# A change to a kernel

A Trainium2 kernel in Tile. Each change is traced through the code before it is run; then its result is given, and at the end why.

## The reference

~~~python
import jax, jax.numpy as jnp
from jax import lax
import numpy as np
D_MODEL = 1024
BATCH = 1
SEQ = 1024
DEPTH = 1
CHUNK = 64
HG_HEADS = 8
HG_DK = 64
HG_DV = 64
HG_WIDTH = HG_HEADS * HG_DK
CONV_WIDTH = 512
CONV_K = 3
N_BRANCH = 2
PEER_HEADS = 8
PEER_NKEYS = 128
PEER_N = PEER_NKEYS * PEER_NKEYS
PEER_QDIM = 256
PEER_HALF = PEER_QDIM // 2
PEER_TOPK = 16
PEER_BLOCK = 128
EPS = 1e-6
IN_SPLITS = [HG_WIDTH] * 4 + [CONV_WIDTH] * 3 + [N_BRANCH * D_MODEL]
IN_COLS = sum(IN_SPLITS)
kernel_name = "hybrid_hgrn2_shortconv_peer_block"
def rmsnorm(x, g):
    xf = x.astype(jnp.float32)
    y = xf * lax.rsqrt(jnp.mean(xf * xf, axis=-1, keepdims=True) + EPS)
    return (y * g.astype(jnp.float32)).astype(x.dtype)
def hgrn2_chunkwise(q, k, log_f, v):
    b_, s_, h_, dk = q.shape
    dv = v.shape[-1]
    nc = s_ // CHUNK
    def to_chunks(t):
        return t.astype(jnp.float32).reshape(b_, nc, CHUNK, h_, t.shape[-1]).transpose(1, 0, 3, 2, 4)
    qc, kc, fc, vc = to_chunks(q), to_chunks(k), to_chunks(log_f), to_chunks(v)
    causal = jnp.tril(jnp.ones((CHUNK, CHUNK), dtype=bool))
    def step(state, inp):
        q_, k_, lf, v_ = inp
        b = jnp.cumsum(lf, axis=-2)
        b_last = b[..., -1:, :]
        o_inter = jnp.einsum('bhtd,bhde->bhte', q_ * jnp.exp(b), state)
        rel = jnp.where(causal[:, :, None], b[..., :, None, :] - b[..., None, :, :], -jnp.inf)
        scores = jnp.einsum('bhtd,bhsd,bhtsd->bhts', q_, k_, jnp.exp(rel))
        o = o_inter + jnp.einsum('bhts,bhse->bhte', scores, v_)
        new_state = (jnp.exp(b_last[..., 0, :])[..., None] * state
                     + jnp.einsum('bhsd,bhse->bhde', k_ * jnp.exp(b_last - b), v_))
        return new_state, o
    s0 = jnp.zeros((b_, h_, dk, dv), jnp.float32)
    _, o = lax.scan(step, s0, (qc, kc, fc, vc))
    return o.transpose(1, 0, 3, 2, 4).reshape(b_, s_, h_, dv)
def causal_depthwise_conv(u, w):
    c = u.shape[-1]
    return lax.conv_general_dilated(
        u, w[:, None, :].astype(u.dtype), window_strides=(1,), padding=[(CONV_K - 1, 0)],
        dimension_numbers=('NWC', 'WIO', 'NWC'), feature_group_count=c)
def peer_ffn(h, w_query, keys1, keys2, expert_u, expert_v):
    b_, s_, d = h.shape
    t = b_ * s_
    hf = h.reshape(t, d)
    q = (hf @ w_query).reshape(t, PEER_HEADS, 2, PEER_HALF)
    s1 = jnp.einsum('thc,hnc->thn', q[:, :, 0], keys1)
    s2 = jnp.einsum('thc,hnc->thn', q[:, :, 1], keys2)
    v1, i1 = lax.top_k(s1, PEER_TOPK)
    v2, i2 = lax.top_k(s2, PEER_TOPK)
    cand_s = (v1[..., :, None] + v2[..., None, :]).reshape(t, PEER_HEADS, PEER_TOPK * PEER_TOPK)
    cand_i = (i1[..., :, None] * PEER_NKEYS + i2[..., None, :]).reshape(t, PEER_HEADS, PEER_TOPK * PEER_TOPK)
    top_s, top_pos = lax.top_k(cand_s, PEER_TOPK)
    idx = jnp.take_along_axis(cand_i, top_pos, axis=-1)
    gate = jax.nn.softmax(top_s.astype(jnp.float32), axis=-1).astype(h.dtype)
    nb = t // PEER_BLOCK
    def block(args):
        hb, ib, gb = args
        act = jax.nn.gelu(jnp.einsum('thkd,td->thk', expert_u[ib], hb), approximate=False)
        return jnp.einsum('thk,thkd->td', gb * act, expert_v[ib])
    out = lax.map(block, (hf.reshape(nb, PEER_BLOCK, d),
                          idx.reshape(nb, PEER_BLOCK, PEER_HEADS, PEER_TOPK),
                          gate.reshape(nb, PEER_BLOCK, PEER_HEADS, PEER_TOPK)))
    return out.reshape(b_, s_, d)
def setup_inputs(seed: int = 0) -> dict:
    key = jax.random.key(seed)
    ks = jax.random.split(key, 18)
    f32 = jnp.float32
    nrm = lambda k, shape, scale: jax.random.normal(k, shape, f32) * scale
    gain = lambda k, shape: 1.0 + 0.02 * jax.random.normal(k, shape, f32)
    return {
        "x": jax.random.normal(ks[0], (BATCH, SEQ, D_MODEL), f32),
        "norm_mix_g": gain(ks[1], (DEPTH, D_MODEL)),
        "w_in": nrm(ks[2], (DEPTH, D_MODEL, IN_COLS), D_MODEL ** -0.5),
        "hg_lb_logits": nrm(ks[3], (DEPTH + 1, HG_WIDTH), 0.1),
        "hg_out_norm_g": gain(ks[4], (DEPTH, HG_WIDTH)),
        "conv_w": nrm(ks[5], (DEPTH, CONV_K, CONV_WIDTH), CONV_K ** -0.5),
        "w_branch_hg": nrm(ks[6], (DEPTH, HG_WIDTH, D_MODEL), HG_WIDTH ** -0.5),
        "w_branch_conv": nrm(ks[7], (DEPTH, CONV_WIDTH, D_MODEL), CONV_WIDTH ** -0.5),
        "w_out": nrm(ks[8], (DEPTH, D_MODEL, D_MODEL), D_MODEL ** -0.5),
        "norm_ffn_g": gain(ks[9], (DEPTH, D_MODEL)),
        "peer_w_query": nrm(ks[10], (DEPTH, D_MODEL, PEER_HEADS * PEER_QDIM), D_MODEL ** -0.5),
        "peer_keys1": nrm(ks[11], (DEPTH, PEER_HEADS, PEER_NKEYS, PEER_HALF), PEER_HALF ** -0.5),
        "peer_keys2": nrm(ks[12], (DEPTH, PEER_HEADS, PEER_NKEYS, PEER_HALF), PEER_HALF ** -0.5),
        "peer_u": nrm(ks[13], (DEPTH, PEER_N, D_MODEL), D_MODEL ** -0.5),
        "peer_v": nrm(ks[14], (DEPTH, PEER_N, D_MODEL), PEER_HEADS ** -0.5),
        "norm_final_g": gain(ks[15], (D_MODEL,)),
    }
def reference(x, norm_mix_g, w_in, hg_lb_logits, hg_out_norm_g, conv_w, w_branch_hg,
              w_branch_conv, w_out, norm_ffn_g, peer_w_query, peer_keys1, peer_keys2,
              peer_u, peer_v, norm_final_g):
    b_, s_, _ = x.shape
    lb_all = jnp.cumsum(jax.nn.softmax(hg_lb_logits.astype(jnp.float32), axis=0), axis=0)
    split_at = list(np.cumsum(IN_SPLITS)[:-1])
    for l in range(DEPTH):
        h = rmsnorm(x, norm_mix_g[l])
        proj = h @ w_in[l]
        hq, hf, hi, hg, cb, cc, ch, gates = jnp.split(proj, split_at, axis=-1)
        lb = lb_all[l]
        q = jax.nn.silu(hq.astype(jnp.float32)) * (HG_DK ** -0.5)
        sig = jax.nn.sigmoid(hf.astype(jnp.float32))
        forget = lb + (1.0 - lb) * sig
        k = 1.0 - forget
        log_f = jnp.log(forget)
        rs = lambda t: t.reshape(b_, s_, HG_HEADS, -1)
        o = hgrn2_chunkwise(rs(q), rs(k), rs(log_f), rs(hi))
        o = o * lax.rsqrt(jnp.mean(o * o, axis=-1, keepdims=True) + EPS)
        o = o * hg_out_norm_g[l].astype(jnp.float32).reshape(HG_HEADS, HG_DV)
        y_a = (o.reshape(b_, s_, HG_WIDTH) * jax.nn.silu(hg.astype(jnp.float32))).astype(x.dtype)
        y_b = cb * causal_depthwise_conv(cc * ch, conv_w[l])
        g_a, g_b = jnp.split(jax.nn.sigmoid(gates), 2, axis=-1)
        merged = g_a * (y_a @ w_branch_hg[l]) + g_b * (y_b @ w_branch_conv[l])
        x = x + merged @ w_out[l]
        x = x + peer_ffn(rmsnorm(x, norm_ffn_g[l]), peer_w_query[l], peer_keys1[l],
                         peer_keys2[l], peer_u[l], peer_v[l])
    return rmsnorm(x, norm_final_g)
_drawn_inputs = setup_inputs
def setup_inputs(seed=0):
    import zlib
    import numpy as np
    out = dict(_drawn_inputs(seed))
    spreads = {}
    factors = {'hg_lb_logits': 4.449,
     'hg_out_norm_g': 11.979,
     'norm_final_g': 23.435,
     'norm_ffn_g': 10.985}
    for name, (base, spread) in spreads.items():
        noise = np.random.default_rng([zlib.crc32(name.encode()), seed]).standard_normal(out[name].shape)
        drawn = base * np.exp(spread * noise) if base else spread * noise
        out[name] = __import__('jax').numpy.asarray(drawn.astype(out[name].dtype))
    for name, factor in factors.items():
        out[name] = (out[name] * factor).astype(out[name].dtype)
    return out
~~~

## The kernel

This version passes the check below. Parts that the changes do not touch are left out, as marked.

~~~python
import contextlib
import types
import numpy as np
import concourse.bacc as bacc
import concourse.bass as bass
import concourse.tile as tile
from concourse import mybir
from concourse.bass_utils import run_bass_kernel_spmd
F32 = mybir.dt.float32
F32R = mybir.dt.float32r
BF16 = mybir.dt.bfloat16
F16 = mybir.dt.float16
I32 = mybir.dt.int32
U32 = mybir.dt.uint32
AF = mybir.ActivationFunctionType
ALU = mybir.AluOpType
AX = mybir.AxisListType
PSUM = bass.MemoryType.PSUM
DRAM = bass.MemoryType.DRAM
P = 128
D = 1024
KK = D // P
TOKENS = 1024
GROUP = 256
CHUNK = 64
HALF = CHUNK // 2
PAIRS = 4
HEADS = 8
TOPK = 16
PICKS = HEADS * TOPK
NKEYS = 128
LEVELS = (32, 16, 8, 4, 2, 1)
EPS = 1e-6
RSQRT_MAGIC = 1597463007.0
BQ, BF, BG, BCB, BCC, BCH, BGA, BGB = 0, 4, 12, 16, 20, 24, 28, 36
NB = [TOPK // (a + 1) for a in range(TOPK)]
OFF = np.concatenate([[0], np.cumsum(NB)[:-1]]).astype(int).tolist()
NCAND = int(sum(NB))
ITEM = {F32: 4, F32R: 4, U32: 4, I32: 4, F16: 2, BF16: 2}
ALWAYS = {"z": (112, 163.5), "g": (300, 325)}
MIXER = {"w": (0, 24), "h0": (24, 32), "h1": (32, 40), "yy": (40, 48), "y": (48, 80), "o": (80, 88), "a": (200, 224.75)}
EXPERTS = {"v": (0, 24), "raw": (24, 32), "s1": (32, 40), "s0": (40, 48), "ht": (48, 80), "e0": (80, 88),
           "e1": (216, 224), "ph": (200, 216)}
TB = 32
DENSE = range(2, 6)
BY_ROW = (0, 1, 6, 7)
IN_PSUM = 3
RUSH = 5.4
ROWS_AT_ONCE = 4
T_REC, T_GATES, T_W, T_POST, T_FRONT, T_PICK = 92.0, 6.4, 55.0, 92.0, 170.0, 10.89
T_SOON, T_ROWS, ROW_STEP = 300.0, 1e4, 7.5
FROM = 2
T_GB, T_FIRST = 27, 40.0
ROW_STEPS, T_DENSE = 290, 1330.0
LEV, GRAM, STATE, MERGE, NORM, PICK, SPREAD, OUT = 11.55, 1.944, 0.864, 4.752, 3.24, 31.25, 1.296, 3.24
def zipped(a, b, every):
    n = 0
    for _ in a:
        yield
        n += 1
        if n % every == 0:
            next(b, None)
            yield
    run_all(b)
def chain(*gens):
    for g in gens:
        yield from g
def run_all(g):
    for _ in g:
        pass
def halves(ap, ln):
    r = ap.rearrange(f"p {'j ' * (len(ap.shape) - 2)}(a two l) -> p {'j ' * (len(ap.shape) - 2)}a two l", two=2, l=ln)
    return r[..., 0, :], r[..., 1, :]
def vector_time(ins):
    n = max(int(np.prod([c for _, c in list(x.ap)[1:]])) for x in (*ins.ins, *ins.outs) if hasattr(x, "ap"))
    return .06 + n / 960
def tensor_time(ins):
    n = int(np.prod([c for _, c in list(ins.outs[0].ap)[1:]]))
    return max(n, 64) * (4 if ins.ins[0].dtype == F32 else 1) / 2400
class Ring:
    def __init__(self, layer, at):
        self.layer, self.at, self.i = layer, list(at), 0
    def take(self, dims, dtype=F32):
        self.i += 1
        return self.layer.view(self.at[(self.i - 1) % len(self.at)], dims, dtype)
    def more(self, at):
        j = self.i % len(self.at)
        self.at, self.i = [*at, *self.at[j:], *self.at[:j]], 0
class Layer:
    def __init__(self, tc, a, out):
        self.tc, self.nc, self.a, self.out = tc, tc.nc, a, out
        self.idx, self.gate, self.pt = {}, {}, {}
        self.clock, self.live = 0, []
        self.mixed = self.merged = self.posted = self.picked = -1
        self.row_steps, self.stop = 0, False
    def view(self, kb, dims, dtype=F32):
        n = int(np.prod(dims)) * ITEM[dtype]
        region, (lo, hi) = next((r, b) for r, b in self.regions.items() if b[0] <= kb < b[1])
        at = round((kb - lo) * 256)
        assert n % 4 == 0 and at + n // 4 <= (hi - lo) * 256, (kb, dims)
        v = self.mem[region][:, at:at + n // 4]
        if dtype is not F32:
            v = v.bitcast(dtype)
        if len(dims) == 1:
            return v
        names = "abcd"[:len(dims)]
        return v.rearrange(f"p ({' '.join(names)}) -> p {' '.join(names)}", **dict(zip(names, dims)))
    def ring(self, kb, size, n=1):
        return Ring(self, kb if isinstance(kb, (list, tuple)) else [kb + size * j for j in range(n)])
    @contextlib.contextmanager
    def fresh(self, name, side="left"):
        with self.tc.tile_pool(name="mem_" + name, bufs=1, side=side) as self.pools[name]:
            self.region(name)
            yield
    def region(self, name):
        lo, hi = self.regions[name]
        self.mem[name] = self.pools[name].tile([P, round((hi - lo) * 256)], F32, tag="mem_" + name, name="mem_" + name)
    def place(self):
        r, M = self.ring, types.SimpleNamespace()
        M.h, M.big = (24, 32), (112, 128)
        M.y, M.yh = 40, 44
        M.xs, M.gmix_kb = r(200, 4, 2), 208
        M.f0, M.f1, M.fu = r(212, 1), r(213, 1), r(214, 1.125)
        M.lev = r(48, 8, 2)
        M.t0, M.t1, M.qs, M.k, M.b, M.hgs = (r(64 + i, 1) for i in range(6))
        M.kb, M.sc = r(70, .5, 2), r(71, .5, 2)
        M.sq, M.hr = r(72, 1), r(73, 1)
        M.v_kb, M.gm, M.u = 74, r(76, 2), r(78, 1.125)
        M.gffn_kb, M.ms, M.xr = 216, r(152, 1, 2), r(144, 2, 2)
        M.s, M.qt, M.kr = r(144, 1, 4), r(148, 1, 2), r(162, .5, 2)
        M.pt_kb = 154
        M.stage, M.ix_kb = r(200, 16), 163
        M.o, M.q = r((80, 84, 220), 4), r((56, 60), 4)
        return M
    def place_picks(self, q):
        r, M, at = self.ring, types.SimpleNamespace(), self.M.big[q]
        M.top_kb, M.topi_kb = at, at + 2
        M.pr, M.fi, M.ci = r(at + 4, 3.25), r(at + 4, 1), r(at + 7.25, 1.625)
        M.cv, M.eq, M.tvp = r(at + 8.875, 1.625), r(at + 8.875, 1.625), r(at + 10.5, .5, 2)
        M.gt, M.pf, M.xf = r(at + 11.5, .5), r(at + 12, .5), r(at + 12.5, .5)
        M.xu, M.i12 = r(at + 13, 1), r(at + 14, 1)
        return M
    def place_dense(self):
        r, M = self.ring, types.SimpleNamespace()
        M.wide = (48, 64)
        M.vhl, M.ph = r(0, 8, 3), r(200, 2, 8)
        M.whi, M.wlo, M.whi_more, M.wlo_more = r(40, 2, 2), r(44, 2, 2), (32, 34), (36, 38)
        M.xe = M.vraw = r(112, 4, 2)
        M.acc_kb = 120
        M.wt, M.ga, M.wraw = r(144, 8, 2), r((124, 126, 160), 2), r(24, 4, 2)
        M.rows = (80, 84, 216, 220)
        return M
    def ps(self):
        return self.psum.tile([P, 512], F32, tag="ps", name="ps")
    def rsqrt(self, out, ms, n):
        v = self.nc.vector
        y = self.small.tile([P, n], F32, tag="rs_y", name="rs_y")
        t = self.small.tile([P, n], F32, tag="rs_t", name="rs_t")
        v.tensor_scalar(y.bitcast(I32), ms.bitcast(I32), -0.5, RSQRT_MAGIC, op0=ALU.mult, op1=ALU.add)
        for i in range(3):
            v.scalar_tensor_tensor(t, y, -0.5, ms, op0=ALU.mult, op1=ALU.mult)
            v.tensor_tensor(t, t, y, op=ALU.mult)
            v.scalar_tensor_tensor(out if i == 2 else y, t, 1.5, y, op0=ALU.add, op1=ALU.mult)
    def rstd(self, xs):
        nc, n = self.nc, len(xs)
        ms = self.small.tile([P, n], F32, tag="ms", name="ms")
        r = self.small.tile([P, n], F32, tag="rstd", name="rstd")
        junk = self.small.tile([P, D], F32, tag="rest", name="junk", bufs=1)
        for i, x in enumerate(xs):
            nc.scalar.activation(junk, x, AF.Square, accum_out=ms[:, i:i + 1])
        nc.vector.tensor_scalar(ms, ms, 1.0 / D, EPS, op0=ALU.mult, op1=ALU.add)
        self.rsqrt(r, ms, n)
        return [r[:, i:i + 1] for i in range(n)]
    def split(self, hi, lo, src):
        self.nc.scalar.activation(hi, src, AF.Copy)
        self.nc.vector.tensor_tensor(lo, src, hi.bitcast(F32), op=ALU.subtract)
    def block(self, src, dims):
        raw = self.wraw.take(dims)
        self.nc.sync.dma_start(raw, src)
        return raw
    def whole(self, w, act, k, n):
        ps = self.ps()[:, :n]
        for kk in range(k):
            self.nc.tensor.matmul(ps, w[:, kk, :], act[:, kk, :], start=kk == 0, stop=kk == k - 1)
        return ps
    def transpose_whole(self, dst, src, t):
        for q in range(2):
            ps = self.ps()
            for j in range(4):
                kk = 4 * q + j
                self.nc.tensor.transpose(ps[:, j * P:(j + 1) * P], src[:, kk * P:(kk + 1) * P], self.ident)
            self.nc.scalar.copy(dst[:, 4 * q:4 * q + 4, t * P:(t + 1) * P], ps.rearrange("p (k t) -> p k t", k=4))
    def weights(self, src, dims):
        rows, cols = dims
        raw, step = self.wraw.take(dims), 512 // cols
        self.nc.sync.dma_start(raw, src)
        w = []
        for i in range(0, rows, step):
            hi, lo = self.whi.take([step, cols], F32R), self.wlo.take([step, cols], F32R)
            self.split(hi, lo, raw[:, i:i + step, :])
            w += [(hi[:, j, :], lo[:, j, :]) for j in range(step)]
        return w
    def mm3(self, ps, lhs, rhs, first, last, **kw):
        (lh, ll), (rh, rl) = lhs, rhs
        mm = self.nc.tensor.matmul
        mm(ps, lh, rh, start=first, stop=False, **kw)
        mm(ps, lh, rl, start=False, stop=False, **kw)
        mm(ps, ll, rh, start=False, stop=last, **kw)
    def proj(self, w, act, k, n):
        ps, mm = self.ps()[:, :n], self.nc.tensor.matmul
        for kk in range(k):
            for part in range(2):
                mm(ps, w[kk][0], act[part][:, kk, :], start=kk == part == 0, stop=False)
            if kk % ROWS_AT_ONCE == ROWS_AT_ONCE - 1:
                for j in range(kk - ROWS_AT_ONCE + 1, kk + 1):
                    mm(ps, w[j][1], act[0][:, j, :], start=False, stop=j == k - 1)
        return ps
    def transpose_split(self, dst, src, t):
        for q in range(2):
            ps = self.ps()
            for j in range(4):
                kk = 4 * q + j
                self.nc.tensor.transpose(ps[:, j * P:(j + 1) * P], src[:, kk * P:(kk + 1) * P], self.ident)
            v = ps.rearrange("p (k t) -> p k t", k=4)
            sl = (slice(None), slice(4 * q, 4 * q + 4), slice(t * P, (t + 1) * P))
            self.split(dst[0][sl], dst[1][sl], v)
    def build(self):
        tc = self.tc
        nt = TOKENS // P
        with (
            tc.tile_pool(name="const", bufs=1) as self.const,
            tc.tile_pool(name="small", bufs=2) as self.small,
            tc.tile_pool(name="picks", bufs=1) as self.picks,
            tc.tile_pool(name="mem_z", bufs=1) as pool_z,
            tc.tile_pool(name="mem_g", bufs=1) as pool_g,
            tc.tile_pool(name="dram", bufs=1, space=DRAM) as self.dram,
            tc.tile_pool(name="psum", bufs=8, space=PSUM) as self.psum,
        ):
# ... lines 239 to 242 left out
            self.x2d = [self.dram.tile([P, D], F32, tag=f"x2d{t}", name=f"x2d{t}") for t in range(nt)]
            self.h2d = [self.dram.tile([P, D], F32, tag=f"h2d{t}", name=f"h2d{t}") for t in range(nt)]
            self.schedule()
    def schedule(self):
        nd, last = len(DENSE) * P, self.place_dense()
        self.wd = self.dram.tile([nd // TB, P, NKEYS, TB], F32, tag="wd", name="wd")
        self.wraw = self.ring(0, 4, 6)
        self.M = M = self.place()
        self.rows = self.ring(300, 4, 4)
        rows = self.gather(BY_ROW)
        with contextlib.ExitStack() as parts:
            for name in ("w", "h0", "h1", "yy", "y", "o"):
                parts.enter_context(self.fresh(name))
            parts.enter_context(self.fresh("a", side="right"))
            self.gmix, self.gffn = self.view(M.gmix_kb, [D]), self.view(M.gffn_kb, [D])
            self.nc.sync.dma_start(self.gmix, self.a["norm_mix_g"].broadcast_to([P, D]))
            G = [types.SimpleNamespace(no=g, n0=GROUP * g, q=g % 2, ready=False, conv=False) for g in range(TOKENS // GROUP)]
            run_all(self.front(G[0], self.first_norm(G[0])))
            self.nc.sync.dma_start(self.gffn, self.a["norm_ffn_g"].broadcast_to([P, D]))
            for g in G:
                must = [(self.recurrence(g), T_REC), (self.gates_b(g), T_GB), (self.gates_a(g), T_GATES)]
                more = []
                if g.no:
                    must.append((self.post(G[g.no - 1]), T_SOON if g.no == 1 else T_POST))
                    more.append((self.picks_of(G[g.no - 1]), T_PICK))
                if g.no + 1 < len(G):
                    nxt = G[g.no + 1]
                    more.append((self.front(nxt, list(self.first_norm(nxt))), T_FRONT if g.no else T_FIRST))
                if g.no == 1:
                    more.append((self.paced(rows), T_ROWS))
                if g.no == FROM:
                    M.lev = self.ring(48, 8)
                    more.append((self.all_gates(DENSE, G[3]), T_W))
                self.together(must, more)
            self.together([(self.post(G[3]), T_POST)], [], True)
        self.regions = ALWAYS | EXPERTS
        with contextlib.ExitStack() as parts:
            for name in ("v", "raw", "s1", "s0", "ht", "e0"):
                parts.enter_context(self.fresh(name))
            for name in ("e1", "ph"):
                parts.enter_context(self.fresh(name, side="right"))
            self.whi, self.wlo, self.wraw = last.whi, last.wlo, last.wraw
            self.rows.more(last.rows)
            self.interleave(zipped(self.dense(last, DENSE[0] * P, nd), self.picks_of(G[3]), 4), rows)
            run_all(rows)
    def paced(self, rows):
        while 0 not in self.idx:
            yield 1
        while not self.stop:
            last = next(i for i in reversed(self.traced()) if i.engine == mybir.EngineType.DVE)
            with self.tc.issue_after(last):
                next(rows)
            self.row_steps += 1
            yield ROW_STEP
    def traced(self):
        return self.nc.cur_bb.bb.instructions
    def together(self, must, more, to_end=False):
        for x in self.live:
            if x.total < T_ROWS:
                x.total = RUSH * x.total
        new = [types.SimpleNamespace(g=g, total=total, done=0, wake=0) for g, total in (*must, *more)]
        self.live += new
        must = [x for x in self.live if x.total < T_ROWS] if to_end else new[:len(must)]
        while any(x in must for x in self.live):
            ready = [x for x in self.live if x.wake <= self.clock]
            if not ready:
                self.clock = min(x.wake for x in self.live)
                continue
            x = min(ready, key=lambda x: x.done / x.total)
            at = len(self.traced())
            pause = next(x.g, "end")
            pe = sum(tensor_time(i) for i in self.traced()[at:] if i.engine == mybir.EngineType.PE)
            self.clock += pe
            x.done += pe + .2
            x.wake = self.clock
            if pause == "end":
                self.live = [y for y in self.live if y is not x]
            else:
                x.wake = self.clock + (pause or 0)
    def interleave(self, main, rows):
        done = 0.0
        at = len(self.traced())
        left, all_pe = ROW_STEPS - self.row_steps, T_DENSE
        m = 0
        for _ in main:
            new = self.traced()[at:]
            at += len(new)
            done += sum(tensor_time(i) for i in new if i.engine == mybir.EngineType.PE)
            mine = [i for i in new if i.engine == mybir.EngineType.DVE]
            due = int(left * done / all_pe) - m
            if due > 0 and mine:
                with self.tc.issue_after(mine[-1]):
                    for _ in range(due):
                        next(rows, None)
                        m += 1
                at = len(self.traced())
    def constants(self):
        nc, a, c = self.nc, self.a, self.const
        def load(name, shape):
            t = c.tile(shape, F32, tag="c_" + name, name="c_" + name)
            nc.sync.dma_start(t, a[name])
            return t
# ... lines 345 to 347 left out
        self.keep = c.tile([P, GROUP], BF16, tag="keep", name="keep")
# ... lines 349 to 351 left out
        self.iota_x = c.tile([P, NCAND], F16, tag="iota_x", name="iota_x")
# ... lines 353 to 357 left out
        self.eps = c.tile([P, 1], F32, tag="eps", name="eps")
        nc.vector.memset(self.eps, EPS)
        m = c.tile([P, PAIRS], F32, tag="lb_m", name="lb_m")
        e = c.tile([P, PAIRS, 2], F32, tag="lb_e", name="lb_e")
        s = c.tile([P, PAIRS], F32, tag="lb_s", name="lb_s")
        self.lb = c.tile([P, PAIRS], F32, tag="lb", name="lb")
        self.oml = c.tile([P, PAIRS], F32, tag="oml", name="oml")
# ... lines 365 to 369 left out
        nc.vector.tensor_tensor(self.lb, e[:, :, 0], s, op=ALU.mult)
        nc.vector.tensor_scalar(self.oml, self.lb, -1.0, 1.0, op0=ALU.mult, op1=ALU.add)
        self.carry = c.tile([P, 4, 2], F32, tag="carry", name="carry")
        nc.vector.memset(self.carry, 0.0)
        self.state = []
        for p in range(PAIRS):
            two = [c.tile([P, P], F32, tag=f"st{p}{i}", name=f"st{p}{i}") for i in range(2)]
            for s_ in two:
                nc.vector.memset(s_, 0.0)
            self.state.append(two)
    def first_norm(self, G):
        nc, a, M = self.nc, self.a, self.M
        xs = [M.xs.take([D]) for _ in range(2)]
        for t, x in enumerate(xs):
            nc.sync.dma_start(x, a["x"][G.n0 + t * P:G.n0 + (t + 1) * P, :])
        for x, r in zip(xs, self.rstd(xs)):
            nc.vector.scalar_tensor_tensor(x, x, r, self.gmix, op0=ALU.mult, op1=ALU.mult)
            yield x
    def front(self, G, xs):
        nc, M, n = self.nc, self.M, GROUP
        G.ready = G.conv = False
        while G.no > 1 and self.posted < G.no - 2:
            yield 1
        G.h = h = self.view(M.h[G.q], [KK, n])
        G.y = y = self.view(M.y, [4, n])
        for t, x in enumerate(xs):
            self.transpose_whole(h, x, t)
            yield
        G.ready = True
        while self.mixed < G.no - 1:
            yield 1
        for j in range(4):
            cc = self.whole(self.w_in(BCC + j), h, KK, n)
            ccs = M.f0.take([n])
            nc.scalar.copy(ccs, cc[:, :n])
            ch = self.whole(self.w_in(BCH + j), h, KK, n)
            u = M.fu.take([n + 2])
            nc.vector.tensor_copy(u[:, 0:2], self.carry[:, j, :])
            nc.vector.tensor_tensor(u[:, 2:], ccs, ch[:, :n], op=ALU.mult)
            nc.vector.tensor_copy(self.carry[:, j, :], u[:, n:n + 2])
            yield
            cb = self.whole(self.w_in(BCB + j), h, KK, n)
            s = M.f1.take([n])
            nc.scalar.activation(s, u[:, 0:n], AF.Copy, scale=self.convw[:, j, 0:1])
            for i in (1, 2):
                nc.vector.scalar_tensor_tensor(s, u[:, i:i + n], self.convw[:, j, i:i + 1], s,
                                               op0=ALU.mult, op1=ALU.add)
            nc.vector.tensor_tensor(y[:, j, :], s, cb[:, :n], op=ALU.mult)
            yield
        G.conv = True
    def w_in(self, blk):
        return self.block(self.a["w_in"][blk], [KK, P])
    def gates_b(self, G):
        nc, M, n = self.nc, self.M, GROUP
        while self.picked < G.no - 2 or not G.conv:
            yield 1
        G.mb = self.view(M.big[G.q], [KK, n])
        for c in range(8):
            gp = self.whole(self.w_in(BGB + c), G.h, KK, n)
            sg = M.u.take([n])
            nc.scalar.activation(sg, gp[:, :n], AF.Sigmoid)
            m = self.whole(self.block(self.a["w_conv"][c], [4, P]), G.y, 4, n)
            nc.vector.tensor_tensor(G.mb[:, c, :], sg, m[:, :n], op=ALU.mult)
            yield
        self.mixed = G.no
    def gates_a(self, G):
        nc, n = self.nc, GROUP
        while self.picked < G.no - 2:
            yield 1
        G.sga = self.view(self.M.big[G.q] + 8, [KK, n])
        for c in range(8):
            gp = self.whole(self.w_in(BGA + c), G.h, KK, n)
            nc.scalar.activation(G.sga[:, c, :], gp[:, :n], AF.Sigmoid)
            yield
    def recurrence(self, G):
        nc, M, n, w = self.nc, self.M, GROUP, self.w_in
        while not G.ready:
            yield 1
        h = G.h
        G.yh = y = self.view(M.yh, [4, n])
        nt = n // P
        v = self.view(M.v_kb, [nt, 2 * P])
        for p in range(PAIRS):
            fp = self.whole(w(BF + p), h, KK, n)
            k, b, fg = M.k.take([n]), M.b.take([n]), M.t1.take([n])
            nc.scalar.activation(fg, fp[:, :n], AF.Sigmoid)
            nc.vector.tensor_scalar(fg, fg, self.oml[:, p:p + 1], self.lb[:, p:p + 1], op0=ALU.mult, op1=ALU.add)
            nc.vector.tensor_scalar(k, fg, -1.0, 1.0, op0=ALU.mult, op1=ALU.add)
            nc.scalar.activation(fg, fg, AF.Ln)
            nc.vector.tensor_tensor_scan(b, self.keep[:, :n], fg, 0.0, op0=ALU.mult, op1=ALU.add)
            yield
            qp = self.whole(w(BQ + p), h, KK, n)
            sg = M.t0.take([n])
            nc.scalar.activation(sg, qp[:, :n], AF.Sigmoid)
            qs = M.qs.take([n])
            nc.vector.scalar_tensor_tensor(qs, qp[:, :n], 0.125, sg, op0=ALU.mult, op1=ALU.mult)
            yield
            lv, el = self.decays(qs, k, b)
            since = self.clock
            gp = self.whole(w(BG + p), h, KK, n)
            hgs = M.hgs.take([n])
            nc.scalar.activation(hgs, gp[:, :n], AF.Sigmoid)
            nc.vector.tensor_tensor(hgs, hgs, gp[:, :n], op=ALU.mult)
            yield
            if p % 2 == 0:
                vps = [self.ps() for _ in range(nt)]
                for kh in range(2):
                    wv = self.block(self.a["w_v"][p // 2, kh], [4, 2 * P])
                    for t in range(nt):
                        tk = slice(t * P, (t + 1) * P)
                        for i in range(4):
                            kk = 4 * kh + i
                            nc.tensor.matmul(vps[t][:, :2 * P], h[:, kk, tk], wv[:, i, :],
                                             start=kk == 0, stop=kk == KK - 1)
                    yield
                for t in range(nt):
                    nc.scalar.copy(v[:, t, :], vps[t][:, :2 * P])
            yield max(since + LEV - self.clock, 0)
            while self.merged < G.no - 1:
                yield 1
            yield from self.chunks(p, lv, el, qs, k, v[:, :, (p % 2) * P:(p % 2) * P + P], hgs, y)
    def post(self, G):
        nc, a, M, n = self.nc, self.a, self.M, GROUP
        nt, n0 = n // P, G.n0
        mg = self.view(M.h[G.q], [KK, n])
        for c in range(8):
            m = self.whole(self.block(a["w_hg"][c], [4, P]), G.yh, 4, n)
            s = M.ms.take([n])
            nc.vector.tensor_tensor(s, G.sga[:, c, :], m[:, :n], op=ALU.mult)
            nc.gpsimd.tensor_tensor(mg[:, c, :], s, G.mb[:, c, :], op=ALU.add)
            yield
        self.merged = G.no
        yield MERGE
        x2 = self.view(M.big[G.q], [nt, D])
        for half in range(2):
            pst = [self.ps() for _ in range(nt)]
            cols = slice(512 * half, 512 * half + 512)
            for q in range(2):
                for kh in range(2):
                    wo = self.block(a["w_out"][2 * half + q, kh], [4, 2 * P])
                    for t in range(nt):
                        tk = slice(t * P, (t + 1) * P)
                        for i in range(4):
# ... lines 513 to 515 left out
                    yield
            for t in range(nt):
                xr = M.xr.take([512])
                nc.sync.dma_start(xr, a["x"][n0 + t * P:n0 + (t + 1) * P, cols])
                nc.vector.tensor_tensor(x2[:, t, cols], pst[t], xr, op=ALU.add)
            yield
        h2 = self.view(M.big[G.q] + 8, [nt, D])
        ht = self.view(M.h[G.q], [KK, n])
        for t, r in enumerate(self.rstd([x2[:, t, :] for t in range(nt)])):
            nc.sync.dma_start(self.x2d[n0 // P + t], x2[:, t, :])
            nc.vector.scalar_tensor_tensor(h2[:, t, :], x2[:, t, :], r, self.gffn, op0=ALU.mult, op1=ALU.mult)
            nc.sync.dma_start(self.h2d[n0 // P + t], h2[:, t, :])
        yield NORM
        for t in range(nt):
            self.transpose_whole(ht, h2[:, t, :], t)
            yield
        G.mem = mem = self.place_picks(G.q)
        G.top = top = self.view(mem.top_kb, [nt, 2 * HEADS, TOPK])
        G.topi = topi = self.view(mem.topi_kb, [nt, 2 * HEADS, TOPK], U32)
        todo = []
        def scores(c, qt):
            kr = M.kr.take([NKEYS])
            nc.sync.dma_start(kr, a["keys"][c])
            sp = self.ps()
            for t in range(nt):
                tk = slice(t * P, (t + 1) * P)
                nc.tensor.matmul(sp[:, tk], qt[:, tk], kr, start=True, stop=True)
            s = M.s.take([n])
            nc.scalar.copy(s, sp[:, :n])
            todo.extend((top[:, t, c, :], topi[:, t, c, :], s[:, t * P:(t + 1) * P]) for t in range(nt))
            if len(todo) == 8:
                self.top16(todo)
                todo.clear()
        last = None
        for c in range(2 * HEADS):
            qp = self.whole(self.block(a["w_query"][c], [KK, P]), ht, KK, n)
            qt = M.qt.take([n])
            nc.scalar.copy(qt, qp[:, :n])
            if last:
                scores(*last)
            last = c, qt
            yield
        scores(*last)
        self.posted = G.no
    def picks_of(self, G):
        while self.posted < G.no:
            yield 1
        for t in range(GROUP // P):
            yield from self.pick(G.n0 // P + t, G.top[:, t], G.topi[:, t], G.mem)
        self.picked = G.no
    def decays(self, qs, k, b):
        nc, m = self.nc, GROUP
        lv = self.M.lev.take([8, m])
        for li, ln in enumerate(LEVELS):
            b0, b1 = halves(b, ln)
            e0, e1 = halves(lv[:, li, :], ln)
            mid = b0[:, :, ln - 1:ln].broadcast_to([P, m // (2 * ln), ln])
            nc.gpsimd.tensor_tensor(e0, mid, b0, op=ALU.subtract)
            nc.gpsimd.tensor_tensor(e1, b1, mid, op=ALU.subtract)
        bc = b.rearrange("p (c l) -> p c l", l=CHUNK)
        ec = lv[:, 6, :].rearrange("p (c l) -> p c l", l=CHUNK)
        nc.gpsimd.tensor_tensor(ec, bc[:, :, CHUNK - 1:CHUNK].broadcast_to([P, m // CHUNK, CHUNK]), bc,
                                op=ALU.subtract)
        nc.scalar.activation(lv[:, 0:7, :], lv[:, 0:7, :], AF.Exp)
        nc.scalar.activation(lv[:, 7, :], b, AF.Exp)
        el = self.small.tile([P, m // CHUNK], F32, tag="el", name="el")
        nc.scalar.activation(el, bc[:, :, CHUNK - 1], AF.Exp)
        for li, ln in enumerate(LEVELS):
            e0, e1 = halves(lv[:, li, :], ln)
            k0, _ = halves(k, ln)
            _, q1 = halves(qs, ln)
            nc.vector.tensor_tensor(e0, e0, k0, op=ALU.mult)
            nc.vector.tensor_tensor(e1, e1, q1, op=ALU.mult)
        nc.vector.tensor_tensor(lv[:, 6, :], lv[:, 6, :], k, op=ALU.mult)
        nc.vector.tensor_tensor(lv[:, 7, :], lv[:, 7, :], qs, op=ALU.mult)
        return lv, el
    def chunks(self, p, lv, el, qs, k, v, hgs, y):
        nc, M, m = self.nc, self.M, GROUP
        ops = [self.ps(), self.ps()]
        for t in range(m // P):
            gps = []
            for j in range(2):
                hd = slice(CHUNK * j, CHUNK * j + CHUNK)
                gp = self.ps()
                gps.append(gp)
                for c in range(2):
                    cols = slice(t * P + c * CHUNK, t * P + c * CHUNK + CHUNK)
                    rows = slice(CHUNK * c, CHUNK * c + CHUNK)
                    for li, ln in enumerate(LEVELS):
                        _, q1 = halves(lv[hd, li, cols], ln)
                        nc.tensor.matmul(gp[rows, li * HALF:(li + 1) * HALF].rearrange("p (a l) -> p a l", l=ln),
                                         lv[hd, li, cols], q1, start=True, stop=True, skip_group_check=True)
                    nc.tensor.matmul(gp[rows, 6 * HALF:8 * HALF], k[hd, cols], qs[hd, cols],
                                     start=True, stop=True, skip_group_check=True)
            kt = self.ps()
            nc.tensor.transpose(kt[:, :P], lv[:, 6, t * P:(t + 1) * P], self.ident)
            kb = M.kb.take([P])
            nc.scalar.copy(kb, kt[:, :P])
            gm, sc = M.gm.take([2, 4 * CHUNK]), M.sc.take([2, CHUNK])
            for j, gp in enumerate(gps):
                nc.vector.tensor_tensor(gm[:, j, :], gp[:, :4 * CHUNK], self.masks, op=ALU.mult)
            for li, ln in enumerate(LEVELS):
                s0, s1 = halves(sc, ln)
                before = halves(gm[:, :, 6 * HALF:], ln)
                part = gm[:, :, li * HALF:(li + 1) * HALF].rearrange("p j (a l) -> p j a l", l=ln)
                if li == 0:
                    nc.scalar.copy(s0, before[0])
                nc.vector.tensor_tensor(s1, s1 if li else before[1], part, op=ALU.add)
            yield GRAM
            for c in range(2):
# ... lines 626 to 628 left out
                o = ops[c][:, t * CHUNK:(t + 1) * CHUNK]
                nc.tensor.matmul(o, s_old, lv[:, 7, cols], start=True, stop=False, skip_group_check=True)
                kv = self.ps()
                for j in range(2):
                    hd = slice(CHUNK * j, CHUNK * j + CHUNK)
                    nc.tensor.matmul(o[hd, :], v[rows, t, hd], sc[rows, j, :], start=False, stop=True,
                                     skip_group_check=True)
                    nc.tensor.matmul(kv[hd, :CHUNK], kb[rows, hd], v[rows, t, hd], start=True, stop=True,
                                     skip_group_check=True)
                last = t * (P // CHUNK) + c
                for j in range(2):
                    hd = slice(CHUNK * j, CHUNK * j + CHUNK)
                    nc.vector.scalar_tensor_tensor(s_new[hd, hd], s_old[hd, hd], el[hd, last:last + 1],
                                                   kv[hd, :CHUNK], op0=ALU.mult, op1=ALU.add)
                self.state[p].reverse()
# ... lines 644 to 650 left out
        mp = self.ps()
        nc.tensor.matmul(mp[:, :m], self.headmean, sq, start=True, stop=True)
        r, t_ = M.hr.take([m]), M.sq.take([m])
        nc.scalar.activation(r, mp[:, :m], AF.Ln, bias=self.eps)
# ... lines 655 to 664 left out
    def top16(self, rows):
        v = self.nc.vector
        width = rows[0][2].shape[-1]
        rest = self.small.tile([P, D], F32, tag="rest", name="rest", bufs=1)
        rest = rest.rearrange("p (i n) -> p i n", i=8)[:, :, :width]
        for val, _, src in rows:
            v.max(val[:, 0:8], src)
        for i, (val, _, src) in enumerate(rows):
            v.match_replace(rest[:, i, :], val[:, 0:8], src, -3.4028234e38)
        for i, (val, _, _) in enumerate(rows):
            v.max(val[:, 8:16], rest[:, i, :])
        for val, pos, src in rows:
            v.max_index(pos[:, 0:8], val[:, 0:8], src)
        for i, (val, pos, _) in enumerate(rows):
            v.max_index(pos[:, 8:16], val[:, 8:16], rest[:, i, :])
    def pick(self, tile_no, top, topi, mem):
# ... lines 681 to 688 left out
        for dst, src in ((cv, v1), (ci, i1)):
            for a_ in range(9):
                wd = NB[a_] if a_ < 8 else 8
                first = src[:, 0, :, a_:a_ + (1 if a_ < 8 else 8)]
                second = src[:, 1, :, 0:NB[a_]]
                if a_ < 8:
                    first = first.broadcast_to([P, HEADS, wd])
                else:
                    second = second.broadcast_to([P, HEADS, wd])
                nc.vector.tensor_tensor(dst[:, :, OFF[a_]:OFF[a_] + wd], first, second, op=ALU.add)
# ... lines 699 to 702 left out
        if for_gather:
            gate = self.picks.tile([P, HEADS, TOPK], F32, tag=f"gate{tile_no}", name="gate")
        else:
            gate = mem.gt.take([HEADS, TOPK])
        nc.vector.tensor_tensor(gate, tv, tv[:, :, 0:1].broadcast_to([P, HEADS, TOPK]), op=ALU.subtract)
        nc.scalar.activation(tv, gate, AF.Exp)
        sm = self.small.tile([P, HEADS], F32, tag="sm", name="sm")
# ... lines 710 to 725 left out
        if for_gather:
            idx = self.picks.tile([P, PICKS], U32, tag=f"idx{tile_no}", name="idx")
# ... lines 728 to 736 left out
        ps = self.ps()
        for i, src in enumerate((i12[:, 1], i12[:, 0], gate)):
            self.tc.keep_in_program_order(nc.tensor.transpose(ps[:, i * P:(i + 1) * P], src, self.ident))
        pt = self.view(self.M.pt_kb + 2 * DENSE.index(tile_no), [2, P, 2, 2], F16)
        keys, gates = pt[:, 0], pt[:, 1]
        for i in range(2):
# ... lines 743 to 748 left out
    def gather(self, tiles):
        nc, a = self.nc, self.a
        BLK = 32
# ... lines 752 to 754 left out
        def fetch(table, t, k):
            r = self.rows.take([D])
            nc.gpsimd.indirect_dma_start(out=r, out_offset=None, in_=a[table],
                                         in_offset=bass.IndirectOffsetOnAxis(ap=self.idx[t][:, k:k + 1], axis=0))
            return r
        def begin(t):
            h2 = self.view(316, [D])
            nc.sync.dma_start(h2, self.h2d[t])
            st[t] = [h2, None, wts.take([PICKS])]
        def finish(t):
            _, acc, _ = st.pop(t)
            gain = self.rows.take([D])
            nc.sync.dma_start(gain, a["norm_final_g"].broadcast_to([P, D]))
            self.last_norm(acc, gain, t)
# ... lines 769 to 800 left out
    def last_norm(self, x, gain, t):
        nc = self.nc
        r, = self.rstd([x])
        nc.vector.scalar_tensor_tensor(x, x, r, gain, op0=ALU.mult, op1=ALU.mult)
        nc.sync.dma_start(self.out[t * P:(t + 1) * P, :], x)
    def all_gates(self, tiles, last):
        nc, M = self.nc, self.M
        T = 8
        while not last.conv:
            yield 1
        ix = self.view(M.ix_kb, [NKEYS], F16)
        nc.vector.tensor_copy(ix, self.iota)
        ix = ix.rearrange("p (k d) -> p k d", d=2).unsqueeze(1).broadcast_to([P, 2 * T, NKEYS // 2, 2])
        todo = []
        def spread():
            o, q, dst, out = todo.pop(0)
            for h in range(2):
                ps = self.ps()
                for j in range(4):
                    tk = 4 * h + j
                    for i in range(2):
                        mm = nc.tensor.matmul(ps[:, j * P:(j + 1) * P], o[:, tk, 0, :], q[:, tk, i, :],
                                              start=i == 0, stop=i == 1)
                        if i == j == 0:
                            self.tc.keep_in_program_order(mm)
                nc.scalar.copy(dst[:, :, 4 * h:4 * h + 4].rearrange("p a t -> p t a"),
                               ps.rearrange("p (t a) -> p t a", t=4))
            if out:
                nc.sync.dma_start(*out)
                yield OUT
        for i_, t in enumerate(tiles):
            while t not in self.pt:
                yield 1
            pt = self.pt[t]
            for tb in range(P // TB):
                stage = M.stage.take([NKEYS, TB])
                for u in range(0, TB, T):
                    keys, gates = pt[:, 0, tb * TB + u:tb * TB + u + T], pt[:, 1, tb * TB + u:tb * TB + u + T]
                    o, q = M.o.take([T, 2, NKEYS], F16), M.q.take([T, 2, NKEYS], F16)
                    nc.vector.tensor_tensor(o.rearrange("p t i (k d) -> p (t i) k d", d=2), ix,
                                            keys.rearrange("p t i d -> p (t i) d").unsqueeze(2)
                                            .broadcast_to([P, 2 * T, NKEYS // 2, 2]), op=ALU.is_equal)
                    first = o[:, :, 1, :].rearrange("p t (k d) -> p t k d", d=2)
                    nc.vector.tensor_tensor(q.rearrange("p t i (k d) -> p t i k d", d=2),
                                            first.unsqueeze(2).broadcast_to([P, T, 2, NKEYS // 2, 2]),
                                            gates.unsqueeze(3).broadcast_to([P, T, 2, NKEYS // 2, 2]), op=ALU.mult)
                    yield SPREAD if todo else 0
                    if todo:
                        yield from spread()
                    todo.append((o, q, stage[:, :, u:u + T],
                                 (self.wd[i_ * (P // TB) + tb], stage) if u + T == TB else None))
        yield SPREAD
        yield from spread()
    def dense(self, M, n0, n):
        nc, a = self.nc, self.a
        nt = n // P
# ... lines 857 to 872 left out
        def second(c):
            raw, vp[c] = M.vraw.take([D]), M.vhl.take([2, D], F32R)
            nc.sync.dma_start(raw, a["peer_v"][c * P:(c + 1) * P, :])
            self.split(vp[c][:, 0], vp[c][:, 1], raw)
        w4 = {}
        def gates(i):
            w4[i] = M.wt.take([n // TB, 4, TB])
            nc.sync.dma_start(w4[i], self.wd[:, :, 4 * i:4 * i + 4, :].rearrange("b p k t -> p b k t"))
# ... lines 881 to 885 left out
        def in_psum(t, c):
            tk = slice(t * P, (t + 1) * P)
            for i, k in ((0, 0), (0, 1), (1, 0)):
                for hf in range(2):
                    nc.tensor.matmul(acc[t][hf], pp[c][i][:, tk], vp[c][:, k, 512 * hf:512 * hf + 512],
                                     start=c == 0 and i == 0 and k == 0,
                                     stop=c == NKEYS - 1 and i == 1)
        def in_sbuf(b, s, hf):
            tk = slice((IN_PSUM + s) * P, (IN_PSUM + s + 1) * P)
            cols = slice(512 * hf, 512 * hf + 512)
            ps = self.ps()
            for c in (2 * b, 2 * b + 1):
                self.mm3(ps, (pp[c][0][:, tk], pp[c][1][:, tk]), (vp[c][:, 0, cols], vp[c][:, 1, cols]),
                         c % 2 == 0, c % 2 == 1)
            nc.vector.tensor_tensor(acc_s[:, s, cols], acc_s[:, s, cols], ps, op=ALU.add)
# ... lines 901 to 948 left out
def blocks(w, cols=P, rows=None):
    k, c = w.shape
    rows = rows or k
    b = w.reshape(k // rows, rows // P, P, c // cols, cols).transpose(3, 0, 2, 1, 4)
    return b[:, 0] if rows == k else b
def shape_constants():
# ... lines 955 to 960 left out
    return {
        "ident": np.eye(P, dtype=np.float32),
        "masks": np.tile(masks, (2, 1)),
        "headmean": np.kron(np.eye(2), np.full((CHUNK, CHUNK), 1.0 / CHUNK)).astype(np.float32),
        "iota": np.tile(np.arange(NKEYS, dtype=np.float32), (P, 1)),
# ... lines 966 to 969 left out
    w_in = i["w_in"][0]
# ... lines 971 to 991 left out
def kernel(**inputs):
    arrays = lay_out(inputs)
    shape = np.asarray(inputs["x"]).shape
    nc = bacc.Bacc("TRN2", target_bir_lowering=False, num_devices=1)
    a = {k: nc.dram_tensor("in_" + k, v.shape, mybir.dt.from_np(v.dtype), kind="ExternalInput").ap()
         for k, v in arrays.items()}
    out = nc.dram_tensor("out", (TOKENS, D), F32, kind="ExternalOutput").ap()
# ... lines 999 to 1003 left out
~~~

## The check

Each version is built for the chip and then run in the instruction-level simulator with its race detector on. The run must end, and the outputs must be finite and agree with the reference within bounds. A version can fail by a data race, a semaphore race, a deadlock, NaN or inf, wrong values, a read of memory that it has not written, or a refusal by the build. The simulator fills memory that was never written with NaN and refuses most reads of bytes that still belong to an earlier tile. Tile gives a tile its slot at its first write; tiles of one tag take their slots in the order in which the code first writes them, while other ready work may be reordered; a deadlock over slots is found when the kernel is built.

## Change 1, to the kernel above

~~~diff
--- before.py
+++ after.py
@@ -21,6 +21,7 @@
 D = 1024
 KK = D // P
 TOKENS = 1024
+GROUPS = (128, 128, 256, 256, 256)
 GROUP = 256
 CHUNK = 64
 HALF = CHUNK // 2
@@ -49,7 +50,7 @@
 ROWS_AT_ONCE = 4
 T_REC, T_GATES, T_W, T_POST, T_FRONT, T_PICK = 92.0, 6.4, 55.0, 92.0, 170.0, 10.89
 T_SOON, T_ROWS, ROW_STEP = 300.0, 1e4, 7.5
-FROM = 2
+FROM = 3
 T_GB, T_FIRST = 27, 40.0
 ROW_STEPS, T_DENSE = 290, 1330.0
 LEV, GRAM, STATE, MERGE, NORM, PICK, SPREAD, OUT = 11.55, 1.944, 0.864, 4.752, 3.24, 31.25, 1.296, 3.24
@@ -256,25 +257,29 @@
             parts.enter_context(self.fresh("a", side="right"))
             self.gmix, self.gffn = self.view(M.gmix_kb, [D]), self.view(M.gffn_kb, [D])
             self.nc.sync.dma_start(self.gmix, self.a["norm_mix_g"].broadcast_to([P, D]))
-            G = [types.SimpleNamespace(no=g, n0=GROUP * g, q=g % 2, ready=False, conv=False) for g in range(TOKENS // GROUP)]
+            G = [types.SimpleNamespace(no=g, n=n, n0=sum(GROUPS[:g]), q=g % 2, share=n / GROUP, ready=False, conv=False)
+                 for g, n in enumerate(GROUPS)]
+            end = G[-1]
             run_all(self.front(G[0], self.first_norm(G[0])))
             self.nc.sync.dma_start(self.gffn, self.a["norm_ffn_g"].broadcast_to([P, D]))
             for g in G:
-                must = [(self.recurrence(g), T_REC), (self.gates_b(g), T_GB), (self.gates_a(g), T_GATES)]
+                must = [(self.recurrence(g), T_REC * g.share), (self.gates_b(g), T_GB * g.share),
+                        (self.gates_a(g), T_GATES * g.share)]
                 more = []
                 if g.no:
-                    must.append((self.post(G[g.no - 1]), T_SOON if g.no == 1 else T_POST))
-                    more.append((self.picks_of(G[g.no - 1]), T_PICK))
+                    old = G[g.no - 1]
+                    must.append((self.post(old), (T_SOON if g.no == 1 else T_POST) * old.share))
+                    more.append((self.picks_of(old), T_PICK * old.share))
                 if g.no + 1 < len(G):
                     nxt = G[g.no + 1]
-                    more.append((self.front(nxt, list(self.first_norm(nxt))), T_FRONT if g.no else T_FIRST))
+                    more.append((self.front(nxt, list(self.first_norm(nxt))), (T_FRONT if g.no else T_FIRST) * nxt.share))
                 if g.no == 1:
                     more.append((self.paced(rows), T_ROWS))
                 if g.no == FROM:
                     M.lev = self.ring(48, 8)
-                    more.append((self.all_gates(DENSE, G[3]), T_W))
+                    more.append((self.all_gates(DENSE, end), T_W))
                 self.together(must, more)
-            self.together([(self.post(G[3]), T_POST)], [], True)
+            self.together([(self.post(end), T_POST)], [], True)
         self.regions = ALWAYS | EXPERTS
         with contextlib.ExitStack() as parts:
             for name in ("v", "raw", "s1", "s0", "ht", "e0"):
@@ -283,7 +288,7 @@
                 parts.enter_context(self.fresh(name, side="right"))
             self.whi, self.wlo, self.wraw = last.whi, last.wlo, last.wraw
             self.rows.more(last.rows)
-            self.interleave(zipped(self.dense(last, DENSE[0] * P, nd), self.picks_of(G[3]), 4), rows)
+            self.interleave(zipped(self.dense(last, DENSE[0] * P, nd), self.picks_of(end), 4), rows)
             run_all(rows)
     def paced(self, rows):
         while 0 not in self.idx:
@@ -379,14 +384,14 @@
             self.state.append(two)
     def first_norm(self, G):
         nc, a, M = self.nc, self.a, self.M
-        xs = [M.xs.take([D]) for _ in range(2)]
+        xs = [M.xs.take([D]) for _ in range(G.n // P)]
         for t, x in enumerate(xs):
             nc.sync.dma_start(x, a["x"][G.n0 + t * P:G.n0 + (t + 1) * P, :])
         for x, r in zip(xs, self.rstd(xs)):
             nc.vector.scalar_tensor_tensor(x, x, r, self.gmix, op0=ALU.mult, op1=ALU.mult)
             yield x
     def front(self, G, xs):
-        nc, M, n = self.nc, self.M, GROUP
+        nc, M, n = self.nc, self.M, G.n
         G.ready = G.conv = False
         while G.no > 1 and self.posted < G.no - 2:
             yield 1
@@ -420,7 +425,7 @@
     def w_in(self, blk):
         return self.block(self.a["w_in"][blk], [KK, P])
     def gates_b(self, G):
-        nc, M, n = self.nc, self.M, GROUP
+        nc, M, n = self.nc, self.M, G.n
         while self.picked < G.no - 2 or not G.conv:
             yield 1
         G.mb = self.view(M.big[G.q], [KK, n])
@@ -433,7 +438,7 @@
             yield
         self.mixed = G.no
     def gates_a(self, G):
-        nc, n = self.nc, GROUP
+        nc, n = self.nc, G.n
         while self.picked < G.no - 2:
             yield 1
         G.sga = self.view(self.M.big[G.q] + 8, [KK, n])
@@ -442,7 +447,7 @@
             nc.scalar.activation(G.sga[:, c, :], gp[:, :n], AF.Sigmoid)
             yield
     def recurrence(self, G):
-        nc, M, n, w = self.nc, self.M, GROUP, self.w_in
+        nc, M, n, w = self.nc, self.M, G.n, self.w_in
         while not G.ready:
             yield 1
         h = G.h
@@ -489,7 +494,7 @@
                 yield 1
             yield from self.chunks(p, lv, el, qs, k, v[:, :, (p % 2) * P:(p % 2) * P + P], hgs, y)
     def post(self, G):
-        nc, a, M, n = self.nc, self.a, self.M, GROUP
+        nc, a, M, n = self.nc, self.a, self.M, G.n
         nt, n0 = n // P, G.n0
         mg = self.view(M.h[G.q], [KK, n])
         for c in range(8):
@@ -543,7 +548,7 @@
             s = M.s.take([n])
             nc.scalar.copy(s, sp[:, :n])
             todo.extend((top[:, t, c, :], topi[:, t, c, :], s[:, t * P:(t + 1) * P]) for t in range(nt))
-            if len(todo) == 8:
+            if len(todo) == 4 * nt:
                 self.top16(todo)
                 todo.clear()
         last = None
@@ -560,11 +565,11 @@
     def picks_of(self, G):
         while self.posted < G.no:
             yield 1
-        for t in range(GROUP // P):
+        for t in range(G.n // P):
             yield from self.pick(G.n0 // P + t, G.top[:, t], G.topi[:, t], G.mem)
         self.picked = G.no
     def decays(self, qs, k, b):
-        nc, m = self.nc, GROUP
+        nc, m = self.nc, b.shape[-1]
         lv = self.M.lev.take([8, m])
         for li, ln in enumerate(LEVELS):
             b0, b1 = halves(b, ln)
@@ -590,7 +595,7 @@
         nc.vector.tensor_tensor(lv[:, 7, :], lv[:, 7, :], qs, op=ALU.mult)
         return lv, el
     def chunks(self, p, lv, el, qs, k, v, hgs, y):
-        nc, M, m = self.nc, self.M, GROUP
+        nc, M, m = self.nc, self.M, qs.shape[-1]
         ops = [self.ps(), self.ps()]
         for t in range(m // P):
             gps = []
~~~

### Trace

1. Hunks in order.
 - `GROUPS = (128, 128, 256, 256, 256)` is new. Tiles map as G0: 0, G1: 1, G2: 2,3, G3: 4,5, G4: 6,7.
 - `FROM` goes 2 -> 3. This moves the trip at which `M.lev` becomes one slot and `all_gates` starts.
 - `schedule`: five groups with `n`, `n0`, `share`, and `q=g % 2`; `end = G[-1]`, totals scaled; `all_gates`, the final `post` and `picks_of` take `end`.
 - `first_norm`: takes `G.n // P` slots of `M.xs`.
 - `front`, `gates_b`, `gates_a`, `recurrence`, `post`: `n = G.n`, which shapes the views at `M.h`, `M.y`, `M.yh` and `M.big`.
 - `post`: flush at `4 * nt`.
 - `picks_of`: trip count from `G.n`.
 - `decays`, `chunks`: `m` from operand shapes.

2. Coverage. `n0` = 0, 128, 256, 512, 768 and the sum is 1024. `G.n0 // P + t` gives tiles 0; 1; 2,3; 4,5; 6,7. `DENSE.index(tile_no)` is asked only for 2 to 5, in G2 and G3, giving `pt` at 154, 156, 158 and 160. Each tile is picked once.

3. Shapes for n=128. `M.lev.take([8, 128])` is 4 KiB in an 8 KiB slot. `G.mb` and `G.sga` are 4 KiB each at big and big+8. `x2` and `h2` are 4 KiB each. `transpose_whole` writes `dst[:, 4q:4q+4, 0:128]`, which fits n=128. The scan reads `self.keep[:, :128]`, a prefix of two whole chunks. `chunks` takes one trip and ends with `last` = 0, 1 against an `el` of 2 columns. The printed shapes agree. Lines 644 to 650 and 655 to 664 are left out.

4. Is `top16` flushed fully? For nt=1 each `scores` adds 1 row and flushes at 4, so 16 rows give 4 flushes. The `M.s` ring has 4 slots and `rest` has 8 places, so no source is overwritten early. For nt=2 the old 8 remains. Closed by `if len(todo) == 4 * nt`.

5. `xs` slots: G0 takes slot 0 (200), G1 slot 1 (204), G2 slots 0 and 1. `first_norm(G2)` runs at the start of trip g=1, through `list(...)`. `front(G1)` has no posted wait, since `G.no > 1` is false, so it transposes slot 1 early in trip 0. In trip 1 `front(G2)` waits for `posted >= 0`. `post(G0)` has total 150 against 46 for the recurrence, so it is preferred and finishes ahead of it. The slots then empty before `first_norm(G3)`.

6. Can the trace loop stall? Trip 3: `gates_b(G3)` needs `picked >= 1`, and `picks_of(G1)` became live in trip 2 behind `post(G1)`. `front(G4)` needs `posted >= 2`, and `post(G2)` is in trip 3's must. `recurrence(G3)` needs `merged >= 2`, set by that same `post(G2)`. No cycle appears.

7. `FROM = 3`: `M.lev = self.ring(48, 8)` leaves 56 to 64 to `M.q`. Recurrence G2 ended as a must of trip 2. `all_gates` waits for `last.conv`, so `front(G4)` has finished with 200 to 216 before `M.stage` is used. Picks of tiles 2,3 come in trip 3 and of 4,5 in trip 4. The shift is consistent with the new grouping.

8. Gather order. Tile 1's `idx` now comes from `picks_of(G1)` in trip 2 instead of directly after tile 0. `paced` waits only for `0 not in self.idx`. Whether rows of tile 1 can be asked for before `self.idx[1]` exists depends on lines 769 to 800, which are left out. Roughly, 290 steps over four tiles is 72 each, at 7.5 or about 540 units for tile 0, which leaves time. No failure is shown.

9. Which half does the last group use? Before, `G[3]` had q=1, so `place_picks(1)` put `at` = 128: `top` 128 to 130, `topi` 130 to 132, scratch up to 143. Now `end` has no=4, so q = 0 and `at = self.M.big[0]` = 112: `top` 112 to 114, `topi` 114 to 116, `pr`/`fi`/`ci` 116 to 120.875, `cv`/`eq` 120.875 to 122.5, `tvp` 122.5 to 123.5, `gt` 123.5, `pf` 124, `xf` 124.5, `xu` 125, `i12` 126 to 127.

10. Who else holds 112 to 128 at that time? `place_dense` has `M.xe = M.vraw = r(112, 4, 2)`, that is 112 to 120; `M.acc_kb = 120`; and `M.ga` at 124, 126 and 160. It uses nothing in 128 to 144. `z` belongs to `ALWAYS`, so both views address the same tile `mem_z`, and no new pool separates them. The dense layout therefore relied on the last picks lying at 128.

11. Do the two overlap in time? `zipped(self.dense(...), self.picks_of(end), 4)` steps `dense` first and takes one step of the picks after every fourth yield. `picks_of(end)` is never stepped before this; `together(..., True)` ran only `post(end)` and what was still live. So `G.top` and `G.topi` of tiles 6 and 7 are still needed when `dense` begins.

12. What is written there? `second(c)` does `M.vraw.take([D])` and a `dma_start` of `peer_v` rows: 4 KiB at 112, covering all of `top` and `topi` (112 to 116), or at 116. The `xe` loads use the same ring; their lines in `dense` are left out. Any first take lands on 112. Tile 7 is read many dense steps later, so its scores are overwritten for certain, and tile 6's almost certainly within the first four steps.

13. Is it a race? All these accesses are views of one tile, whose dependencies Tile tracks in traced order. The pick reads of `topi` therefore wait for the DMA and read fp32 bits through a U32 view. Bits such as 0x3Dxxxxxx are about 1e9. `ci` is built from these "indices" by `nc.vector.tensor_tensor(dst..., first, second, op=ALU.add)`, and `idx` then lies far above 16383. The memory was written, in order, so neither a race nor an unwritten read arises here.

14. Use of the bad index: `indirect_dma_start(... in_=a[table], in_offset=IndirectOffsetOnAxis(ap=self.idx[t][:, k:k + 1], axis=0))` carries no bound in the printed call. The tables have 16384 rows, so a row number near 1e9 leaves the tensor. The conversion lines of `pick` are left out, but nothing printed clamps it. The Trainium skill does not say what the simulator does with such an index.

15. The reverse direction: `cv` and `tvp` write 120.875 to 123.5, inside `acc_s` at 120 (one tile of D fp32, 120 to 124), and `pf` and `xf` write over `ga`. The dense output of tile 5 would be wrong even if the gather survived. These are finite values, seen only when outputs are compared at the end.

16. Weighing. Slots, shapes, waits and the `FROM` shift hold. The parity of the last group does not: its picks share 112 to 128 with the dense buffers on every schedule. The first visible effect is the gather of tile 6 or 7 with float bits as row numbers, an access out of bounds met while running. If such rows were tolerated, the outcome would be wrong values. The forecast is a failure by out-of-bounds access, with wrong values as the second choice.

Verdict before the run: it reads memory that it has not written, or goes out of bounds (chance of passing: 4 in 100).

### Result

The version produced NaN or inf.

~~~text
NonfiniteError: mem_z_75 has 50 nan elements, 0.048828125%
~~~

## Trying a fix

Steps 9 to 12 and the overlap of step 15 hold: `mem_z_75` is the `z` region shared by both layouts. The percentage means 102400 elements, 128 × 8 × 2 × 50; the 50 NaNs equal `NCAND`, likely one overwritten pick operand, broadcast. The last group needs `q` = 1.

~~~diff
--- before.py
+++ after.py
@@ -258,5 +258,5 @@
             self.gmix, self.gffn = self.view(M.gmix_kb, [D]), self.view(M.gffn_kb, [D])
             self.nc.sync.dma_start(self.gmix, self.a["norm_mix_g"].broadcast_to([P, D]))
-            G = [types.SimpleNamespace(no=g, n=n, n0=sum(GROUPS[:g]), q=g % 2, share=n / GROUP, ready=False, conv=False)
+            G = [types.SimpleNamespace(no=g, n=n, n0=sum(GROUPS[:g]), q=(len(GROUPS) - g) % 2, share=n / GROUP, ready=False, conv=False)
                  for g, n in enumerate(GROUPS)]
             end = G[-1]
~~~

The halves become 1, 0, 1, 0, 1, so the last picks lie in 128 to 143, clear of the dense buffers at 112 to 128 and from 144. Neighbouring groups still alternate, and the `posted` and `picked` waits span two groups as before. Totals and trace order stay the same. The remaining risk is a left-out line that assumes a half for the first group, or a wrong value in the smaller groups that the NaN hid. Chance of passing: 85 in 100.

The patched version passed the check.

The pass confirms that the half of the last group was the fault. The patch cures it: `q=(len(GROUPS) - g) % 2` gives 1, 0, 1, 0, 1 and keeps the five groups, and no printed overlap is given up. The cause's "one overwritten pick operand, broadcast" was a guess at left-out lines of `pick`, and the pass does not show which operand held NaN. The patched version was not run on a chip.

## Why change 1 failed

The rule is the code's own memory plan: whatever half the last picks use must be free in the phase that `zipped` interleaves with them. Before the change there were four groups, so `G[3]` had q = 1 and its picks lay at 128 to 143, which the printed dense layout does not use. A chip would compute from the same overwritten bytes, so its results would be wrong too (not run).

The trace in hindsight. The trace found the cause, but the outcome that it predicted was not the one reported: the run stopped on NaN in `mem_z`. Steps 9 to 12 decided it, from q = 0, `at` = 112 and the zipped order. Step 16's "The first visible effect is the gather of tile 6 or 7" was not borne out, since the reported effect is a NaN in the region itself, likely inside `pick`. Nor was step 15's "These are finite values, seen only when outputs are compared at the end" as a guide to the outcome, though whether the NaN lay in the bytes that step 15 names is not shown. Steps 8, 12, 13 and 14 leaned on left-out lines of `gather`, `dense` and `pick`. The patched version changes only `q`, which also removes step 15's overlap with `acc_s` and `ga`; its pass settles the doubts on grouping, `FROM` and the flush for this check.

To carry over. When the number of groups that alternate between two halves of a buffer changes, recompute which half the last group holds, and check that against every fixed address of the phase that overlaps its remaining work.
